# A change to a kernel

A Trainium2 kernel in Tile for eight cores. Each change is traced through the code before it is run; then its result is given, and at the end why.

## The inputs

From the reference program:

~~~python
D_MODEL = 1024
BATCH = 1
SEQ = 2048
DEPTH = 1
HEAD_DIM = 64
SWA_HEADS = 8
SWA_KV_HEADS = 2
SWA_GROUP = SWA_HEADS // SWA_KV_HEADS
WINDOW = 128
ATTN_BLOCK = 128
HG_HEADS = 4
HG_DK = 64
HG_DV = 64
HG_CHUNK = 16
MEM_LEN = 256
MEM_HEADS = 4
N_BUCKETS = 32
MAX_DISTANCE = 128
N_EXPERTS = 16
N_GROUPS = 4
EXPERTS_PER_GROUP = N_EXPERTS // N_GROUPS
TOP_K = 2
D_EXPERT = 512
MOE_BLOCK = 256
LN_EPS = 1e-5
RMS_EPS = 1e-6
ALPHA = (2 * DEPTH) ** 0.25
BETA = (8 * DEPTH) ** -0.25
SPLITS = (SWA_HEADS * HEAD_DIM, SWA_KV_HEADS * HEAD_DIM, SWA_KV_HEADS * HEAD_DIM,
          HG_HEADS * HG_DK, HG_HEADS * HG_DK, HG_HEADS * HG_DV, HG_HEADS * HG_DV,
          MEM_HEADS * HEAD_DIM)
IN_WIDTH = sum(SPLITS)
MIX_WIDTH = SWA_HEADS * HEAD_DIM + HG_HEADS * HG_DV + MEM_HEADS * HEAD_DIM
kernel_name = "hybrid_swa_hgrn2_memory_moe_deepnorm"
_drawn_inputs = setup_float32
def setup_float32(seed: int = 0) -> dict:
    key = jax.random.key(0)
    ks = jax.random.split(key, 20)
    def normal(k, shape, scale):
        return jax.random.normal(k, shape, jnp.float32) * scale
    col_scale = jnp.concatenate([jnp.full((wd,), s, jnp.float32) for wd, s in
                                 zip(SPLITS, (1.0, 1.0, BETA, 1.0, 1.0, BETA, 1.0, 1.0))])
    mem_scale = jnp.concatenate([jnp.ones((MEM_HEADS * HEAD_DIM,), jnp.float32),
                                 jnp.full((MEM_HEADS * HEAD_DIM,), BETA, jnp.float32)])
    return {
        "x": normal(ks[0], (BATCH, SEQ, D_MODEL), 1.0),
        "mem": normal(ks[1], (BATCH, MEM_LEN, D_MODEL), 1.0),
        "w_in": normal(ks[2], (DEPTH, D_MODEL, IN_WIDTH), D_MODEL ** -0.5) * col_scale,
        "b_in": normal(ks[3], (DEPTH, IN_WIDTH), 0.02),
        "w_mem_kv": normal(ks[4], (DEPTH, D_MODEL, 2 * MEM_HEADS * HEAD_DIM), D_MODEL ** -0.5) * mem_scale,
        "attn_sinks": normal(ks[5], (DEPTH, SWA_HEADS), 0.5),
        "rel_bias": normal(ks[6], (N_BUCKETS, SWA_HEADS), 0.5),
        "hgrn_lb_logits": normal(ks[7], (DEPTH, HG_HEADS * HG_DK), 1.0),
        "hgrn_norm": 1.0 + normal(ks[8], (DEPTH, HG_DV), 0.02),
        "w_out": normal(ks[9], (DEPTH, MIX_WIDTH, D_MODEL), MIX_WIDTH ** -0.5 * BETA),
        "ln1_g": 1.0 + normal(ks[10], (DEPTH, D_MODEL), 0.02),
        "ln1_b": normal(ks[11], (DEPTH, D_MODEL), 0.02),
        "w_router": normal(ks[12], (D_MODEL, N_EXPERTS), D_MODEL ** -0.5),
        "router_bias": normal(ks[13], (N_EXPERTS,), 0.01),
        "w_gate": normal(ks[14], (DEPTH, N_EXPERTS, D_MODEL, D_EXPERT), D_MODEL ** -0.5),
        "w_up": normal(ks[15], (DEPTH, N_EXPERTS, D_MODEL, D_EXPERT), D_MODEL ** -0.5),
        "w_down": normal(ks[16], (DEPTH, N_EXPERTS, D_EXPERT, D_MODEL), D_EXPERT ** -0.5 * BETA),
        "ln2_g": 1.0 + normal(ks[17], (DEPTH, D_MODEL), 0.02),
        "ln2_b": normal(ks[18], (DEPTH, D_MODEL), 0.02),
    }
def setup_float32(seed=0):
    import zlib
    import numpy as np
    out = dict(_drawn_inputs(seed))
    spreads = {}
    factors = {'attn_sinks': 8.0, 'hgrn_norm': 5.371, 'ln2_g': 2.879, 'ln2_b': 2.903}
    for name, (base, spread) in spreads.items():
        noise = np.random.default_rng([zlib.crc32(name.encode()), seed]).standard_normal(out[name].shape)
        drawn = base * np.exp(spread * noise) if base else spread * noise
        out[name] = __import__('jax').numpy.asarray(drawn.astype(out[name].dtype))
    for name, factor in factors.items():
        out[name] = (out[name] * factor).astype(out[name].dtype)
    return out
def setup_inputs():
    return {k: jnp.asarray(v).astype(jnp.bfloat16) for k, v in setup_float32(0).items()}
~~~

## The kernel

This version passes the check below. Parts that the changes do not touch are left out, as marked.

~~~python
import math
import ml_dtypes
import numpy as np
import concourse.bass as bass
from concourse import mybir
from concourse.replica_groups import get_cc_xor_peer_info
F32 = mybir.dt.float32
BF16 = mybir.dt.bfloat16
U8 = mybir.dt.uint8
AF = mybir.ActivationFunctionType
OP = mybir.AluOpType
AX = mybir.AxisListType
RG = [list(range(8))]
ALPHA = 2.0 ** 0.25
LN_EPS = 1e-5
RMS_EPS = 1e-6
NEG = -1.0e30
CAP = 32
SUB = CAP // 2
LEVELS = (128, 64, 32, 16)
MESH = ("core_a", "core_b", "hbm")
def input_shard_spec():
    return {
        "w_gate": (None, MESH, None, None),
        "w_up": (None, MESH, None, None),
        "w_down": (None, MESH, None, None),
    }
LATE = 27136
class _Bump:
    def __init__(self, pool, base):
        self.pool, self.cur, self.off = pool, base, {}
    def tile(self, shape, dtype, name, tag=None, bufs=1):
        key = tag or name
        if key not in self.off:
            n = int(np.prod(shape[1:])) * mybir.dt.size(dtype)
            self.off[key] = self.cur
            self.cur += bufs * (-(-n // 32) * 32)
        return self.pool.tile(shape, dtype, name=name, tag=key, bufs=bufs, offset=self.off[key])
def _bucket_onehot():
    d = np.arange(128)
    large = 16 + (np.log(np.maximum(d, 1).astype(np.float32) / np.float32(16)) / math.log(8.0) * 16).astype(np.int32)
    b = np.where(d < 16, d, np.minimum(large, 31))
    oh = np.zeros((32, 128), np.float32)
    oh[b, d] = 1.0
    return oh
def _level_masks():
    s = np.arange(128)[:, None]
    t = np.arange(128)[None, :]
    out = []
    for z in LEVELS:
        h = z // 2
        out.append((s // z == t // z) & (s % z < h) & (t % z >= h))
    out.append((s // 8 == t // 8) & (s <= t))
    return np.stack(out, 1).astype(np.uint8)
def _flags():
    f = np.zeros((8, 128, 16), np.float32)
    for c in range(8):
        f[c, :, 0:8] = (np.arange(8) < c)[None, :]
        f[c, :, 8] = NEG if c == 0 else -NEG
    return f
def kernel(tc, ins, outs):
# ... lines 62 to 64 left out
    def const(arr, name):
        return nc.inline_tensor(np.ascontiguousarray(arr), name=name)
# ... lines 67 to 80 left out
    f_dram = nc.dram_tensor("f_dram", [8, 16384], BF16)
    from contextlib import ExitStack
    ctx = ExitStack()
    with ctx:
        per = ctx.enter_context(tc.sbuf_pool(name="per", bufs=1))
        psum = ctx.enter_context(tc.psum_pool(name="psum", bufs=8))
        def ps(dt=F32):
            if dt == F32:
                return psum.tile([128, 512], F32, name="ps", tag="ps")
            return psum.tile([128, 1024], BF16, name="psb", tag="ps")
        ev = [0]
        def evac(out_ap, in_ap, scale=None):
            ev[0] += 1
            if ev[0] % 2:
                if scale is None:
                    nc.vector.tensor_copy(out_ap, in_ap)
                else:
                    nc.vector.tensor_scalar(out_ap, in_ap, float(scale), None, OP.mult)
            else:
                nc.scalar.activation(out_ap, in_ap, AF.Copy, scale=1.0 if scale is None else float(scale))
        mm = nc.tensor.matmul
        ident = per.tile([128, 128], BF16, name="ident")
        tri = per.tile([128, 128], BF16, name="tri")
        ones = per.tile([128, 384], BF16, name="ones")
        flags = per.tile([128, 16], F32, name="flags")
        xr = per.tile([128, 3, 1024], BF16, name="xr")
        w_out = per.tile([128, 8, 1024], BF16, name="w_out", tag="w_out")
        wg0 = per.tile([128, 8, 512], BF16, name="wg0", tag="wg0")
        wu0 = per.tile([128, 8, 512], BF16, name="wu0", tag="wu0")
        wd0 = per.tile([128, 4, 1024], BF16, name="wd0")
        lnp = per.tile([128, 4, 1024], BF16, name="lnp")
        wrb = per.tile([128, 8, 16], BF16, name="wrb")
        rb = per.tile([128, 16], BF16, name="rb")
        nhalf = per.tile([128, 8], F32, name="nhalf")
        iota = per.tile([128, CAP], BF16, name="iota")
        mix = per.tile([128, 2, 1024], BF16, name="mix")
        nc.scalar.preload_act_table_set("natural_log_exp_and_others")
        nc.vector.memset(ones[:], 1.0)
        nc.vector.memset(nhalf[:], -0.5)
        nc.gpsimd.iota(iota[:], [[1, CAP]], base=0, channel_multiplier=0, allow_small_or_imprecise_dtypes=True)
        x = ins["x"]
        ld = nc.sync.dma_start
        ld(out=ident[:], in_=c_ident[:, :])
        ld(out=xr[:, 1, :], in_=x[0, bass.ds(pid * 256, 128), :])
        ld(out=xr[:, 2, :], in_=x[0, bass.ds(pid * 256 + 128, 128), :])
        arena = ctx.enter_context(tc.sbuf_pool(name="arena", bufs=1))
        lt = _Bump(arena, 0)
        fr = _Bump(arena, LATE)
        bk = _Bump(arena, LATE)
        bx = _Bump(arena, 0)
        w_in = per.tile([128, 8, 2048], BF16, name="w_in", tag="w_in")
        bpad = fr.tile([128, 2048], BF16, name="bpad")
        nc.gpsimd.memset(bpad[:], 0.0)
        nc.gpsimd.dma_start(out=bpad[0:1, :], in_=ins["b_in"][0:1, :])
        w_in_d = ins["w_in"][0, :, :].rearrange("(k p) c -> p k c", p=128)
        def load_win(lo, hi):
            ld(out=w_in[:, :, lo:hi], in_=w_in_d[:, :, lo:hi])
        load_win(1024, 1280)
        oh = fr.tile([32, 128], BF16, name="oh")
        ld(out=oh[:], in_=c_oh[:, :])
        rel = fr.tile([32, 8], BF16, name="rel")
# ... lines 142 to 146 left out
        nw = fr.tile([128, 64], BF16, name="nw")
        ld(out=nw[:], in_=ins["hgrn_norm"][0:1, :].to_broadcast([128, 64]))
        load_win(512, 768)
        swap = fr.tile([128, 128], BF16, name="swap")
        ld(out=swap[:], in_=c_swap[:, :])
        load_win(0, 512)
        masks = fr.tile([128, 5, 128], U8, name="masks")
        ld(out=masks[:], in_=c_mask[:, :, :])
        sink = fr.tile([128, 8], BF16, name="sink")
        ld(out=sink[:], in_=ins["attn_sinks"][0:1, :].to_broadcast([128, 8]))
        load_win(1792, 2048)
        lnr = per.tile([128, 128], BF16, name="lnr")
# ... lines 159 to 162 left out
        wo_own = fr.tile([128, 1024], BF16, name="wo_own")
# ... lines 164 to 166 left out
        alid = per.tile([128, 2, 128], BF16, name="alid")
        ld(out=alid[:], in_=c_alid[:, :, :])
        memr = fr.tile([128, 2, 1024], BF16, name="memr")
        ld(out=memr[:], in_=ins["mem"][0, :, :].rearrange("(t p) d -> p t d", p=128))
        wmem = fr.tile([128, 8, 512], BF16, name="wmem")
        ld(out=wmem[:], in_=ins["w_mem_kv"][0, :, :].rearrange("(k p) c -> p k c", p=128))
        selt = lt.tile([128, 12, 128], BF16, name="selt")
        ld(out=selt[:], in_=c_sel[:, :, :])
        ql = fr.tile([128, 5, 4, 128], BF16, name="ql")
        kl = fr.tile([128, 5, 4, 128], BF16, name="kl")
        nc.gpsimd.memset(ql[:], 0.0)
        nc.gpsimd.memset(kl[:], 0.0)
        kTz = lt.tile([128, 2, 2, 384], BF16, name="kTz")
        nc.gpsimd.memset(kTz[:], 0.0)
        sbd = fr.tile([128, 4, 128], BF16, name="sbd")
        nc.gpsimd.memset(sbd[:], 0.0)
        sc = fr.tile([128, 2, 4, 128], BF16, name="sc")
        nc.gpsimd.memset(sc[:], 0.0)
        mkz = lt.tile([128, 4, 256], BF16, name="mkz")
        nc.gpsimd.memset(mkz[:], 0.0)
        nmb = fr.tile([128, 2, 128], BF16, name="nmb")
# ... lines 188 to 193 left out
        tb = fr.tile([128, 8, 128], BF16, name="tb")
# ... lines 195 to 206 left out
        circ = fr.tile([128, 8, 128], BF16, name="circ")
# ... lines 208 to 211 left out
        xT = per.tile([128, 8, 384], BF16, name="xT")
        for t in (1, 2, 0):
# ... lines 214 to 216 left out
            evac(xT[:, :, t * 128 : (t + 1) * 128], p[:].rearrange("p (k q) -> p k q", k=8))
        def proj_T(o_ap, lhs, lhs_b, lo, hi):
            mm(o_ap, lhsT=lhs_b, rhs=ones[:, 0 : hi - lo] if hi - lo <= 256 else None, start=True, stop=False)
            for k in range(8):
                mm(o_ap, lhsT=lhs(k), rhs=xT[:, k, lo:hi], start=False, stop=(k == 7))
        def proj_R(o_ap, t, lo, hi):
            mm(o_ap, lhsT=ones[:, 0:128], rhs=bpad[:, lo:hi], start=True, stop=False)
            for k in range(8):
                mm(o_ap, lhsT=xT[:, k, t * 128 : (t + 1) * 128], rhs=w_in[:, k, lo:hi], start=False, stop=(k == 7))
        pf = ps()
        for ct in range(2):
            c0 = 1024 + ct * 128
            proj_T(pf[:, ct * 256 : ct * 256 + 256], lambda k: w_in[:, k, c0 : c0 + 128], bpad[:, c0 : c0 + 128], 128, 384)
        fab = fr.tile([128, 512], F32, name="fab", tag="t2", bufs=3)
        lf = fr.tile([128, 512], F32, name="lf")
        lkk = fr.tile([128, 512], F32, name="lkk", tag="t2", bufs=3)
        nc.scalar.activation(fab[:], pf[:], AF.Abs)
        nc.scalar.activation(fab[:], fab[:], AF.Exp, scale=-1.0)
        nc.scalar.activation(fab[:], fab[:], AF.Ln, bias=1.0)
        nc.vector.scalar_tensor_tensor(lf[:], pf[:], 0.0, fab[:], OP.min, OP.subtract)
        nc.vector.tensor_tensor(lkk[:], lf[:], pf[:], OP.subtract)
        nc.vector.tensor_scalar(lf[:], lf[:], -20.0, None, OP.max)
        bcum = fr.tile([128, 4, 128], F32, name="bcum")
        onesf = fr.tile([128, 128], F32, name="onesf")
# ... lines 241 to 245 left out
        kb = fr.tile([128, 4, 128], F32, name="kb")
        nc.vector.tensor_tensor(kb[:], lkk[:].rearrange("p (u t) -> p u t", u=4), bcum[:], OP.subtract)
        pq = ps()
        for ct in range(2):
            c0 = 768 + ct * 128
            proj_T(pq[:, ct * 256 : ct * 256 + 256], lambda k: w_in[:, k, c0 : c0 + 128], bpad[:, c0 : c0 + 128], 128, 384)
        qth = fr.tile([128, 512], F32, name="qth", tag="t2", bufs=3)
        qq = fr.tile([128, 4, 128], F32, name="qq")
# ... lines 254 to 257 left out
        vh = fr.tile([128, 2, 256], BF16, name="vh")
        gs = fr.tile([128, 2, 256], F32, name="gs")
        gth = fr.tile([128, 2, 256], F32, name="gth", tag="t2", bufs=3)
# ... lines 261 to 272 left out
        qT = lt.tile([128, 4, 256], BF16, name="qT")
        vaug = lt.tile([128, 3, 2, 65], BF16, name="vaug")
# ... lines 275 to 296 left out
        gb = per.tile([128, 16], F32, name="gb")
        gbb = per.tile([128, 16], BF16, name="gbb")
# ... lines 299 to 302 left out
        wrf = per.tile([128, 8, 16], F32, name="wrf")
        wr2 = per.tile([128, 8, 32], BF16, name="wr2")
        wra = per.tile([128, 8, 32], BF16, name="wra")
        nc.gpsimd.tensor_tensor(wrf[:], wrb[:], gb[:, 0:8].unsqueeze(2).to_broadcast([128, 8, 16]), OP.mult)
        nc.gpsimd.tensor_copy(wr2[:, :, 0:16], wrf[:])
        nc.gpsimd.tensor_tensor(wr2[:, :, 16:32], wrf[:], wr2[:, :, 0:16], OP.subtract)
        nc.gpsimd.tensor_scalar(wrf[:], wrf[:], ALPHA, None, OP.mult)
        nc.gpsimd.tensor_copy(wra[:, :, 0:16], wrf[:])
        nc.gpsimd.tensor_tensor(wra[:, :, 16:32], wrf[:], wra[:, :, 0:16], OP.subtract)
        def qk_tmp():
            return (
                fr.tile([128, 512], F32, name="qe", tag="qe", bufs=2),
                fr.tile([128, 512], F32, name="ke", tag="ke", bufs=2),
            )
        for li, z in enumerate(LEVELS):
# ... lines 318 to 325 left out
            kev = ke[:, 0:256].rearrange("p (n z) -> p n z", z=h)
            nc.vector.tensor_tensor(qev, bv[:, :, h:z], ref, OP.subtract)
            nc.gpsimd.tensor_tensor(kev, kv[:, :, 0:h], ref, OP.add)
            nc.scalar.activation(qev, qev, AF.Exp)
# ... lines 330 to 337 left out
        ref = bv[:, :, 3:4].to_broadcast([128, 64, 8])
        nc.vector.tensor_tensor(qe[:].rearrange("p (n z) -> p n z", z=8), bv, ref, OP.subtract)
        nc.gpsimd.tensor_tensor(
            ke[:].rearrange("p (n z) -> p n z", z=8), kb[:].rearrange("p u (n z) -> p (u n) z", z=8), ref, OP.add
# ... lines 342 to 347 left out
        qb = fr.tile([128, 4, 128], BF16, name="qb")
# ... lines 349 to 351 left out
        kpe = fr.tile([128, 4, 128], F32, name="kpe", tag="t2", bufs=3)
        kp = fr.tile([128, 4, 128], BF16, name="kp")
        kpe_done = nc.gpsimd.tensor_tensor(kpe[:], kb[:], bcum[:, :, 127:128].to_broadcast([128, 4, 128]), OP.add)
        nc.scalar.activation(kp[:], kpe[:], AF.Exp)
        dd = fr.tile([128, 4], F32, name="dd")
# ... lines 357 to 360 left out
        kpt = fr.tile([128, 4, 128], BF16, name="kpt")
# ... lines 362 to 366 left out
        ud = fr.tile([128, 4, 64], F32, name="ud")
# ... lines 368 to 370 left out
        msg = fr.tile([128, 2, 65], F32, name="msg")
# ... lines 372 to 376 left out
        allmsg = fr.tile([128, 8, 2, 65], F32, name="allmsg")
        with tc.collective(replica_groups=RG, shared_outs=[allmsg[:]], sems=1) as cc:
            (r,) = cc.sems
            inc = cc.remote_dma_broadcast_einops(allmsg[:], msg[:], remote_sem=r, repeat="R p c f -> S p R c f")
            cc.wait_inc(r, inc, acquire=[allmsg[:]])
            sent = cc.last_trigger
        def ld(out, in_):
            i = nc.sync.dma_start(out=out, in_=in_)
            tc.add_manual_dep(
                i.ins, sent.ins.name, mybir.DependencyInfo(mybir.DependencyClass.Sync, mybir.DependencyReason.DATA), reason="after send"
            )
        def load_expert(e, g, u, d):
            ld(out=g, in_=ins["w_gate"][0, e].rearrange("(k p) c -> p k c", p=128))
            ld(out=u, in_=ins["w_up"][0, e].rearrange("(k p) c -> p k c", p=128))
            ld(out=d, in_=ins["w_down"][0, e].rearrange("(k p) c -> p k c", p=128))
        ld(out=w_out[:], in_=ins["w_out"][0, :, :].rearrange("(k p) c -> p k c", p=128))
        load_expert(0, wg0[:], wu0[:], wd0[:])
        for i, nm_ in enumerate(("ln1_g", "ln1_b", "ln2_g", "ln2_b")):
            ld(out=lnp[:, i, :], in_=ins[nm_][0:1, :].to_broadcast([128, 1024]))
        for li in range(5):
            for par in range(2):
# ... lines 398 to 414 left out
        biasc = lt.tile([128, 8, 128], BF16, name="biasc")
        biasp = lt.tile([128, 8, 128], BF16, name="biasp")
        biasp0 = fr.tile([128, 8, 128], BF16, name="biasp0")
        with tc.issue_after(kpe_done.ins):
            nc.gpsimd.affine_select(
                out=biasc[:], in_=circ[:], pattern=[[0, 8], [1, 128]], compare_op=OP.is_ge, fill=NEG, base=0,
# ... lines 421 to 425 left out
            )
        with tc.issue_after(msg_done.ins):
            nc.vector.tensor_scalar(biasp0[:], biasp[:], flags[:, 8:9], None, OP.min)
        mx = fr.tile([128, 2, 12], F32, name="mx")
        esk = lt.tile([128, 2, 8], F32, name="esk")
        nmT = lt.tile([128, 2, 128], BF16, name="nmT")
# ... lines 432 to 447 left out
        dm = fr.tile([128, 8, 2], F32, name="dm")
        fb = flags[:, 0:8].unsqueeze(2).to_broadcast([128, 8, 2])
        nc.vector.scalar_tensor_tensor(dm[:], allmsg[:, :, :, 64], -1.0, fb, OP.add, OP.mult)
        nc.vector.tensor_scalar(dm[:], dm[:], 1.0, None, OP.add)
        for ct in range(2):
# ... lines 453 to 455 left out
        sin = fr.tile([128, 2, 2, 64], F32, name="sin")
# ... lines 457 to 468 left out
        mqT = fr.tile([128, 2, 256], BF16, name="mqT")
# ... lines 470 to 474 left out
        memT = fr.tile([128, 8, 256], BF16, name="memT")
# ... lines 476 to 491 left out
        mva = lt.tile([128, 2, 4, 65], BF16, name="mva")
# ... lines 493 to 501 left out
        woT = fr.tile([128, 8, 128], BF16, name="woT", tag="t2", bufs=3)
# ... lines 503 to 506 left out
        brow = per.tile([128, 16], F32, name="brow")
        csum = per.tile([128, 16], F32, name="csum")
        w2own = fr.tile([128, 32], BF16, name="w2own")
        w2f = fr.tile([128, 3, 16], F32, name="w2f")
# ... lines 511 to 524 left out
        nc.gpsimd.tensor_copy(w2own[:, 0:16], w2f[:, 0, :])
        nc.gpsimd.tensor_tensor(w2own[:, 16:32], w2f[:, 0, :], w2own[:, 0:16], OP.subtract)
        w2all = per.tile([128, 8, 32], BF16, name="w2all")
        with tc.collective(replica_groups=RG, shared_outs=[w2all[:]], sems=1) as cc:
            (r,) = cc.sems
            inc = cc.remote_dma_broadcast_einops(w2all[:], w2own[:], remote_sem=r, repeat="R p f -> S p R f")
            cc.wait_inc(r, inc, acquire=[w2all[:]])
# ... lines 532 to 542 left out
        hsq = fr.tile([128, 2, 256], F32, name="hsq", tag="t2", bufs=3)
        hms = fr.tile([128, 2, 4], F32, name="hms")
        ho = fr.tile([128, 2, 256], F32, name="ho", tag="t2", bufs=3)
# ... lines 546 to 579 left out
        rec = lt.tile([128, 2, 12], F32, name="rec")
        pm = lt.tile([128, 2, 4, 256], BF16, name="pm")
        prs = {}
        def swa_probs(b, g):
            pr = lt.tile([128, 2, 4, 128], BF16, name="pr", tag="pr", bufs=3)
# ... lines 585 to 616 left out
        def mem_probs(ct):
            for kt in range(2):
                p = ps()
                for h2 in range(2):
                    h = ct * 2 + h2
                    o = p[:, h2 * 256 : h2 * 256 + 256]
                    mm(o, lhsT=mkz[:, h, kt * 128 : kt * 128 + 128], rhs=mqT[:, ct, :], start=True, stop=False)
                    mm(o, lhsT=selt[:, 8 + h, :], rhs=nmT[:].rearrange("p b q -> p (b q)"), start=False, stop=True)
                nc.scalar.activation(pm[:, kt, ct * 2 : ct * 2 + 2, :].rearrange("p h q -> p (h q)"), p[:], AF.Exp)
# ... lines 626 to 647 left out
        w2 = per.tile([128, 8, 2048], BF16, name="w2", tag="w_in")
        wg = [wg0[:], w2[:, :, 0:512]]
        wu = [wu0[:], w2[:, :, 512:1024]]
        wd = [wd0[:], w2[:, 0:4, 1024:2048]]
        load_expert(1, wg[1], wu[1], wd[1])
        mixT = bk.tile([128, 8, 256], BF16, name="mixT")
        st = bk.tile([128, 2, 2, 6], F32, name="st")
        ag = bk.tile([128, 2, 3], F32, name="ag")
        zb = bk.tile([128, 2, 1024], BF16, name="zb")
        lg = bk.tile([128, 2, 16], F32, name="lg")
        raw = bk.tile([128, 2, 2, 16], F32, name="raw")
        sg = bk.tile([128, 2, 16], F32, name="sg")
        se = bk.tile([128, 2, 16], F32, name="se")
        hi = bk.tile([128, 2, 4, 2], F32, name="hi")
        lo = bk.tile([128, 2, 4, 2], F32, name="lo")
        m1 = bk.tile([128, 2, 4], F32, name="m1")
        m2 = bk.tile([128, 2, 4], F32, name="m2")
        t1 = bk.tile([128, 2, 4], F32, name="t1")
        gm = bk.tile([128, 2], F32, name="gm")
        isb = bk.tile([128, 2, 4], F32, name="isb")
        mk = bk.tile([128, 2, 16], F32, name="mk")
        mkb = bk.tile([128, 2, 16], BF16, name="mkb")
        gw = bk.tile([128, 2, 16], F32, name="gw")
        gsum = bk.tile([128, 2], F32, name="gsum")
        pos = bk.tile([128, 2, 16], F32, name="pos")
        posb = bk.tile([128, 2, 16], BF16, name="posb")
        ohd = bk.tile([128, 2, 2, 8, CAP], BF16, name="ohd")
        ohw = bk.tile([128, 2, 2, 2, 8, SUB], BF16, name="ohw")
        recv = [bk.tile([128, 8, 2, 8, CAP], BF16, name=f"recv{b}") for b in range(2)]
        x1 = bk.tile([128, 1024], F32, name="x1")
        xh = bk.tile([128, 2, 2, 1024], BF16, name="xh")
        pn = [None, None]
        def ln_rstd(b):
            nc.vector.bn_aggr(ag[:, b, 0:2], st[:, b])
            nc.vector.tensor_scalar(ag[:, b, 1:2], ag[:, b, 1:2], LN_EPS, None, OP.add)
            nc.gpsimd.tensor_tensor(ag[:, b, 1:2], ag[:, b, 1:2], nhalf[:, 0:1], OP.pow)
        def mix_T(b):
            for c, e in ((0, nc.vector.tensor_copy), (1, nc.scalar.copy)):
                p = ps(BF16)
                for k in range(4):
                    kk = (k + 4 * (1 - c)) if b else k + 4 * c
                    nc.tensor.transpose(p[:, k * 128 : (k + 1) * 128], mix[:, b, kk * 128 : kk * 128 + 128], ident[:])
                k0 = 4 * (1 - c) if b else 4 * c
                e(mixT[:, k0 : k0 + 4, b * 128 : (b + 1) * 128], p[:, 0:512].rearrange("p (k q) -> p k q", k=4))
        def mix_residual(b):
            pn[b] = [ps(), ps()]
            for n in range(2):
                for h in range(2):
                    mm(pn[b][n][:], lhsT=alid[:, h, :], rhs=xr[:, 1 + b, n * 512 : n * 512 + 512], start=(h == 0), stop=False)
        def logits(b):
            pl = ps()
            for k in range(8):
                mm(pl[:, 0:32], lhsT=xT[:, k, 128 + b * 128 : 256 + b * 128], rhs=wra[:, k, :], start=(k == 0), stop=False)
            for k in range(8):
                mm(pl[:, 0:32], lhsT=mixT[:, k, b * 128 : b * 128 + 128], rhs=w2all[:, k, :], start=False, stop=(k == 7))
            nc.scalar.copy(raw[:, b], pl[:, 0:32].rearrange("p (h e) -> p h e", h=2))
            nc.vector.tensor_tensor(lg[:, b, :], raw[:, b, 0, :], raw[:, b, 1, :], OP.add)
        def out_proj(b, n):
            for k in range(8):
                mm(
                    pn[b][n][:], lhsT=mixT[:, k, b * 128 : b * 128 + 128], rhs=w_out[:, k, n * 512 : n * 512 + 512],
                    start=False, stop=(k == 7),
                )
            nc.vector.bn_stats(st[:, b, n, :], pn[b][n][:])
        def route(b):
            ln_rstd(b)
            nc.vector.tensor_scalar(ag[:, b, 0:1], ag[:, b, 0:1], -1.0, None, OP.mult)
            nc.vector.scalar_tensor_tensor(lg[:, b, :], csum[:], ag[:, b, 0:1], lg[:, b, :], OP.mult, OP.add)
            nc.vector.scalar_tensor_tensor(lg[:, b, :], lg[:, b, :], ag[:, b, 1:2], brow[:], OP.mult, OP.add)
            nc.scalar.activation(lg[:, b, :], lg[:, b, :], AF.Tanh, scale=0.5)
            nc.vector.tensor_scalar(sg[:, b], lg[:, b], 0.5, 0.5, OP.mult, OP.add)
            nc.vector.tensor_tensor(se[:, b], sg[:, b], rb[:], OP.add)
            s4 = se[:, b].rearrange("p (g i) -> p g i", i=4)
            nc.vector.tensor_tensor(hi[:, b], s4[:, :, 0:2], s4[:, :, 2:4], OP.max)
            nc.vector.tensor_tensor(lo[:, b], s4[:, :, 0:2], s4[:, :, 2:4], OP.min)
            nc.vector.tensor_tensor(m1[:, b], hi[:, b, :, 0], hi[:, b, :, 1], OP.max)
            nc.vector.tensor_tensor(t1[:, b], hi[:, b, :, 0], hi[:, b, :, 1], OP.min)
            nc.vector.tensor_tensor(m2[:, b], lo[:, b, :, 0], lo[:, b, :, 1], OP.max)
            nc.vector.tensor_tensor(m2[:, b], m2[:, b], t1[:, b], OP.max)
            nc.vector.tensor_tensor(t1[:, b], m1[:, b], m2[:, b], OP.add)
# ... lines 728 to 732 left out
        def normed(b):
            nc.vector.tensor_tensor(ag[:, b, 2:3], ag[:, b, 0:1], ag[:, b, 1:2], OP.mult)
            for n in range(2):
                nc.scalar.activation(
                    zb[:, b, n * 512 : n * 512 + 512], pn[b][n][:], AF.Identity, scale=ag[:, b, 1:2], bias=ag[:, b, 2:3]
                )
        def positions(b):
            p = ps()
            mm(p[:, 0:16], lhsT=tri[:], rhs=mkb[:, b, :], start=True, stop=True)
            nc.vector.scalar_tensor_tensor(pos[:, b], p[:, 0:16], 1.0, mkb[:, b, :], OP.add, OP.mult)
            nc.vector.tensor_scalar(posb[:, b], pos[:, b], -1.0, None, OP.add)
            for el in range(2):
                posv = posb[:, b, :].rearrange("p (s e) -> p e s", e=2)
                nc.vector.tensor_tensor(
                    ohd[:, b, el], iota[:].unsqueeze(1).to_broadcast([128, 8, CAP]),
                    posv[:, el].unsqueeze(2).to_broadcast([128, 8, CAP]), OP.is_equal,
                )
        def dispatch(b):
            send = bk.tile([128, 8, 2, 8, CAP], BF16, name=f"send{b}", tag="snd", bufs=2)
            for d in range(8):
# ... lines 753 to 760 left out
                else:
                    nc.vector.tensor_scalar(send[:, :, :, d], pv, gb[:, d : d + 1], gb[:, 8 + d : 9 + d], OP.mult, OP.add)
            with tc.collective(replica_groups=RG, shared_outs=[recv[b][:]], sems=1) as cc:
                (r,) = cc.sems
                inc = cc.remote_dma_broadcast_einops(
                    recv[b][:], send[:], remote_sem=r, rearrange="R p S e d c -> S p R e d c"
# ... lines 767 to 772 left out
            nc.vector.tensor_scalar(gw[:, b], gw[:, b], gsum[:, b : b + 1], None, OP.mult)
            with tc.issue_after(sent.ins):
                for el in range(2):
                    gwv = gw[:, b, :].rearrange("p (s e) -> p e s", e=2)
# ... lines 777 to 779 left out
                    )
                nc.gpsimd.tensor_tensor(x1[:], zb[:, b, :], lnp[:, 0, :], OP.mult)
                nc.gpsimd.tensor_tensor(x1[:], x1[:], lnp[:, 1, :], OP.add)
                nc.gpsimd.tensor_scalar(x1[:], x1[:], ALPHA, None, OP.mult)
                nc.gpsimd.tensor_copy(xh[:, b, 0, :], x1[:])
                nc.gpsimd.tensor_tensor(xh[:, b, 1, :], x1[:], xh[:, b, 0, :], OP.subtract)
        mix_T(0)
        mix_residual(0)
# ... lines 788 to 790 left out
        logits(0)
        with tc.high_priority():
            route(0)
        last = swa_probs(1, 1)
        swa_out(1, 0)
        mem_out(1)
        mix_residual(1)
        with tc.issue_after(last.ins):
            normed(0)
        positions(0)
        swa_out(1, 1)
        mix_T(1)
        dispatch(0)
        out_proj(1, 0)
        out_proj(1, 1)
        logits(1)
        route(1)
        normed(1)
        cmx = bk.tile([128, 1], F32, name="cmx")
        call = bk.tile([128, 8, 1], F32, name="call")
        cmi = bk.tile([128, 1], mybir.dt.int32, name="cmi")
        def count_slots():
            p = ps()
            mm(p[:, 0:32], lhsT=ones[:, 0:128], rhs=mkb[:].rearrange("p b e -> p (b e)"), start=True, stop=True)
            nc.vector.tensor_reduce(cmx[:], p[:, 0:32], AX.X, OP.max)
            with tc.collective(replica_groups=RG, shared_outs=[call[:]], sems=1) as cc:
                (r,) = cc.sems
                inc = cc.remote_dma_broadcast_einops(call[:], cmx[:], remote_sem=r, repeat="R p c -> S p R c")
                cc.wait_inc(r, inc, acquire=[call[:]])
        def fullest():
            nc.vector.tensor_reduce(cmi[:], call[:].rearrange("p r c -> p (r c)"), AX.X, OP.max)
            return nc.values_load(cmi[0:1, 0:1], min_val=0, max_val=128)
        comb = bk.tile([128, 2, 2, 2, 128], BF16, name="comb")
        hT = [bk.tile([128, 4, 2, 2, 8, SUB], BF16, name=f"hT{el}") for el in range(2)]
        sil = bk.tile([128, 2, 256], F32, name="sil")
        yrecv = [[bx.tile([128, 2, 1024], BF16, name=f"yrecv{b}{el}") for el in range(2)] for b in range(2)]
        nsil = [0]
        def up(el, b, ms):
            for m in ms:
                pg = ps()
                pp = ps()
                for p, wt in ((pg, wg[el]), (pp, wu[el])):
                    for k in range(8):
                        mm(
                            p[:, 0:256], lhsT=wt[:, k, m * 128 : m * 128 + 128], rhs=recv[b][:, :, el, k, :],
                            start=(k == 0), stop=(k == 7),
                        )
                sl = sil[:, nsil[0] % 2]
                nsil[0] += 1
                nc.scalar.activation(sl, pg[:, 0:256], AF.Silu)
                nc.vector.tensor_tensor(
                    hT[el][:, m, b].rearrange("p q s a -> p s q a"),
                    sl.rearrange("p (s q a) -> p s q a", s=8, a=SUB),
                    pp[:, 0:256].rearrange("p (s q a) -> p s q a", s=8, a=SUB), OP.mult
                )
        def comb_T(b):
            p = ps(BF16)
            for el in range(2):
                for hf in range(2):
                    i = el * 2 + hf
                    nc.tensor.transpose(p[:, i * 128 : (i + 1) * 128], ohw[:, b, el, hf].rearrange("p s a -> p (s a)"), ident[:])
            evac(comb[:, b].rearrange("p e q t -> p (e q t)"), p[:, 0:512])
        def down(el, b):
            ysend = bk.tile([128, 2, 1024], BF16, name=f"ys{el}{b}", tag="ys", bufs=2)
            for hf in range(2):
                for n in range(2):
                    p = ps()
                    for m in range(4):
                        mm(
                            p[:], lhsT=hT[el][:, m, b, hf].rearrange("p s a -> p (s a)"),
                            rhs=wd[el][:, m, n * 512 : n * 512 + 512], start=(m == 0), stop=(m == 3),
                        )
                    evac(ysend[:, hf, n * 512 : n * 512 + 512], p[:])
            yr = yrecv[b][el]
            with tc.collective(replica_groups=RG, shared_outs=[yr[:]], sems=1) as cc:
                (r,) = cc.sems
                inc = cc.remote_dma_broadcast_einops(yr[:], ysend[:], remote_sem=r, rearrange="R (S a) b c -> S (R a) b c")
                cc.wait_inc(r, inc, acquire=[yr[:]])
        def residual(b, first=False, last=False):
            for n in range(2):
                for h in range(2):
                    mm(
                        pn[b][n][:], lhsT=ident[:], rhs=xh[:, b, h, n * 512 : n * 512 + 512], start=(first and h == 0),
                        stop=(last and h == 1),
                    )
        def combine(b, el, first=False, last=False):
            for n in range(2):
                for hf in range(2):
                    mm(
                        pn[b][n][:], lhsT=comb[:, b, el, hf, :], rhs=yrecv[b][el][:, hf, n * 512 : n * 512 + 512],
                        start=(first and hf == 0), stop=(last and hf == 1),
                    )
        ob = bx.tile([128, 2, 1024], BF16, name="ob")
        fin = [
            per.tile([128, 8, 1024], BF16, name="fin0", tag="w_out"),
            per.tile([128, 8, 512], BF16, name="fin1", tag="wg0"),
            per.tile([128, 8, 512], BF16, name="fin2", tag="wu0"),
        ]
        fpc = [fin[0][:, :, 0:512], fin[0][:, :, 512:1024], fin[1][:], fin[2][:]]
        def finish(b):
            so = [fin[0][:]] if b == 0 else [fin[1][:], fin[2][:]]
            with tc.collective(replica_groups=RG, shared_outs=so, sems=2, stream=f"out{b}") as cc:
                for n in range(2):
                    nc.vector.bn_stats(st[:, b, n, :], pn[b][n][:])
                ln_rstd(b)
                nc.vector.tensor_scalar(ag[:, b, 0:1], ag[:, b, 0:1], -1.0, None, OP.mult)
                for n in range(2):
                    lo = n * 512
                    rt = bx.tile([128, 512], F32, name="res", tag="res", bufs=2)
                    t = rt[:]
                    nc.vector.scalar_tensor_tensor(t, pn[b][n][:], ag[:, b, 0:1], lnp[:, 2, lo : lo + 512], OP.add, OP.mult)
                    nc.vector.scalar_tensor_tensor(
                        ob[:, b, lo : lo + 512], t, ag[:, b, 1:2], lnp[:, 3, lo : lo + 512], OP.mult, OP.add
                    )
                    f = fpc[b * 2 + n]
                    r = cc.sems[n]
                    ov = out[0, :, :].rearrange("(r t p) c -> t p r c", p=128, t=2)[b][:, :, lo : lo + 512]
                    for arm in tc.SwitchCoreId([mybir.EngineType.Pool, mybir.EngineType.SP], n=128):
                        rank = arm.logical % 8
                        if rank:
                            to = get_cc_xor_peer_info(arm.logical, rank)
                            cc.remote_dma(
                                f[:, rank, :], ob[:, b, lo : lo + 512], remote_sem=r, pid=to.peer_pid,
                                routing_id=to.peer_routing_id, dma_engine_mask=to.peer_dma_mask,
                            )
                        else:
                            if n == 0:
                                cc.wait_entry_barrier(synchronizes=so)
                            inc = 0
                            for rr in range(1, 8):
                                inc += bin(get_cc_xor_peer_info(arm.logical + rr, rr).peer_dma_mask).count("1")
                            cc.wait_inc(r, inc, acquire=[f])
                            nc.sync.dma_start(out=ov[:, 0, :], in_=ob[:, b, lo : lo + 512])
                            nc.sync.dma_start(out=ov[:, 1:8, :], in_=f[:, 1:8, :])
        def spill(count):
            fb = _Bump(arena, bk.off["snd"])
            fx = _Bump(arena, bk.off["x1"])
            fm = _Bump(arena, bk.off["mixT"])
            with tc.If(count > CAP):
                with tc.For_i(0, 3, 1):
                    nc.vector.tensor_scalar(posb[:], posb[:], -float(CAP), None, OP.add)
                    for b in range(2):
                        for el in range(2):
                            foh = fb.tile([128, 8, CAP], BF16, name="foh")
                            fow = fb.tile([128, 2, 8, SUB], BF16, name="fow")
                            fsend = fb.tile([128, 8, 8, CAP], BF16, name="fsend")
                            frecv = fb.tile([128, 8, 8, CAP], BF16, name="frecv")
                            fh = fb.tile([128, 4, 2, 8, SUB], BF16, name="fh")
                            fsil = fb.tile([128, 256], F32, name="fsil")
                            fys = fb.tile([128, 2, 1024], BF16, name="fys")
                            fyr = fm.tile([128, 2, 1024], BF16, name="fyr")
                            fct = fx.tile([128, 2, 128], BF16, name="fct")
                            ftm = fx.tile([128, 512], F32, name="ftm")
                            pv = posb[:, b, :].rearrange("p (s e) -> p e s", e=2)[:, el]
                            gv = gw[:, b, :].rearrange("p (s e) -> p e s", e=2)[:, el]
                            nc.vector.tensor_tensor(
                                foh[:], iota[:].unsqueeze(1).to_broadcast([128, 8, CAP]),
                                pv.unsqueeze(2).to_broadcast([128, 8, CAP]), OP.is_equal,
                            )
                            nc.vector.tensor_tensor(
                                fow[:].rearrange("p q s a -> p s q a"), foh[:].rearrange("p s (q a) -> p s q a", q=2),
                                gv.unsqueeze(2).unsqueeze(3).to_broadcast([128, 8, 2, SUB]), OP.mult,
                            )
                            for d in range(8):
                                p = ps()
                                mm(
                                    p[:, 0:256], lhsT=zb[:, b, d * 128 : d * 128 + 128], rhs=foh[:].rearrange("p s c -> p (s c)"),
                                    start=True, stop=True,
                                )
                                nc.vector.tensor_scalar(
                                    fsend[:, :, d], p[:, 0:256].rearrange("p (s c) -> p s c", s=8), gb[:, d : d + 1],
                                    gb[:, 8 + d : 9 + d], OP.mult, OP.add,
                                )
                            with tc.collective(replica_groups=RG, shared_outs=[frecv[:]], sems=1) as cc:
                                (r,) = cc.sems
                                inc = cc.remote_dma_broadcast_einops(
                                    frecv[:], fsend[:], remote_sem=r, rearrange="R p S d c -> S p R d c"
                                )
                                cc.wait_inc(r, inc, acquire=[frecv[:]])
                            for m in range(4):
                                pg = ps()
                                pp = ps()
                                for p, wt in ((pg, wg[el]), (pp, wu[el])):
                                    for k in range(8):
                                        mm(
                                            p[:, 0:256], lhsT=wt[:, k, m * 128 : m * 128 + 128], rhs=frecv[:, :, k, :],
                                            start=(k == 0), stop=(k == 7),
                                        )
                                nc.scalar.activation(fsil[:], pg[:, 0:256], AF.Silu)
                                nc.vector.tensor_tensor(
                                    fh[:, m].rearrange("p q s a -> p s q a"), fsil[:].rearrange("p (s q a) -> p s q a", s=8, a=SUB),
                                    pp[:, 0:256].rearrange("p (s q a) -> p s q a", s=8, a=SUB), OP.mult,
                                )
                            for hf in range(2):
                                for n in range(2):
                                    p = ps()
                                    for m in range(4):
                                        mm(
                                            p[:], lhsT=fh[:, m, hf].rearrange("p s a -> p (s a)"),
                                            rhs=wd[el][:, m, n * 512 : n * 512 + 512], start=(m == 0), stop=(m == 3),
                                        )
                                    nc.vector.tensor_copy(fys[:, hf, n * 512 : n * 512 + 512], p[:])
                            with tc.collective(replica_groups=RG, shared_outs=[fyr[:]], sems=1) as cc:
                                (r,) = cc.sems
                                inc = cc.remote_dma_broadcast_einops(fyr[:], fys[:], remote_sem=r, rearrange="R (S a) b c -> S (R a) b c")
                                cc.wait_inc(r, inc, acquire=[fyr[:]])
                            p = ps(BF16)
                            for hf in range(2):
                                nc.tensor.transpose(p[:, hf * 128 : hf * 128 + 128], fow[:, hf].rearrange("p s a -> p (s a)"), ident[:])
                            nc.vector.tensor_copy(fct[:].rearrange("p q t -> p (q t)"), p[:, 0:256])
                            for n in range(2):
                                p = ps()
                                for hf in range(2):
                                    mm(
                                        p[:], lhsT=fct[:, hf, :], rhs=fyr[:, hf, n * 512 : n * 512 + 512],
                                        start=(hf == 0), stop=(hf == 1),
                                    )
                                xv = xh[:, b, :, n * 512 : n * 512 + 512]
                                nc.vector.tensor_tensor(ftm[:], p[:], xv[:, 0], OP.add)
                                nc.vector.tensor_tensor(ftm[:], ftm[:], xv[:, 1], OP.add)
                                nc.vector.tensor_copy(xv[:, 0], ftm[:])
                                nc.vector.tensor_tensor(xv[:, 1], ftm[:], xv[:, 0], OP.subtract)
        up(0, 0, range(4))
        positions(1)
        count_slots()
        up(1, 0, range(2))
        dispatch(1)
        up(1, 0, range(2, 4))
        comb_T(0)
        down(0, 0)
        down(1, 0)
        up(0, 1, range(4))
        spill(fullest())
        pn[0] = [ps(), ps()]
        combine(0, 0, first=True)
        combine(0, 1)
        residual(0, last=True)
        finish(0)
        up(1, 1, range(4))
        comb_T(1)
        down(0, 1)
        down(1, 1)
        pn[1] = [ps(), ps()]
        residual(1, first=True)
        combine(1, 0)
        combine(1, 1, last=True)
        front_order.__exit__(None, None, None)
        finish(1)
~~~

## The check

Each version is built for the chip and then run in the instruction-level simulator with its race detector on. The run must end, and the outputs must be finite and agree with the reference within bounds. A version can fail by a data race, a semaphore race, a deadlock, NaN or inf, wrong values, a read of memory that it has not written, or a refusal by the build. The simulator fills memory that was never written with NaN and refuses most reads of bytes that still belong to an earlier tile. Tile gives a tile its slot at its first write; tiles of one tag take their slots in the order in which the code first writes them, while other ready work may be reordered; a deadlock over slots is found when the kernel is built. The race detector takes semaphore waits and drains, with what follows from them, as order. Queue order serves between TensorE's matmuls and transposes, except in the row-tile case below; on another engine it does not order a compute instruction's write after an earlier compute instruction's read, whatever the distance. It also counts as data races, when nothing orders them, two engines on one PSUM bank and 32-partition quadrant, reads included; two matmuls from different row tiles of one tiling mode into one bank and quadrant; and two Pool instructions in which different Q7 cores both read or both write the same 16 partitions, the cores being counted from each operand's start partition. A wait on an engine's compute instruction covers its earlier compute instructions. Most reads of SBUF or PSUM bytes last written under another tensor's name are refused, padding included.

## Change 1, to the kernel above

~~~diff
--- before.py
+++ after.py
@@ -881,24 +881,25 @@
                         start=(first and hf == 0), stop=(last and hf == 1),
                     )
         ob = bx.tile([128, 2, 1024], BF16, name="ob")
+        fz = _Bump(arena, bk.off["snd"])
         fin = [
             per.tile([128, 8, 1024], BF16, name="fin0", tag="w_out"),
-            per.tile([128, 8, 512], BF16, name="fin1", tag="wg0"),
-            per.tile([128, 8, 512], BF16, name="fin2", tag="wu0"),
+            fz.tile([128, 8, 512], BF16, name="fin1"),
+            fz.tile([128, 8, 512], BF16, name="fin2"),
         ]
         fpc = [fin[0][:, :, 0:512], fin[0][:, :, 512:1024], fin[1][:], fin[2][:]]
-        def finish(b):
+        def finish(b, src, stream):
             so = [fin[0][:]] if b == 0 else [fin[1][:], fin[2][:]]
-            with tc.collective(replica_groups=RG, shared_outs=so, sems=2, stream=f"out{b}") as cc:
+            with tc.collective(replica_groups=RG, shared_outs=so, sems=2, stream=stream) as cc:
                 for n in range(2):
-                    nc.vector.bn_stats(st[:, b, n, :], pn[b][n][:])
+                    nc.vector.bn_stats(st[:, b, n, :], src[n])
                 ln_rstd(b)
                 nc.vector.tensor_scalar(ag[:, b, 0:1], ag[:, b, 0:1], -1.0, None, OP.mult)
                 for n in range(2):
                     lo = n * 512
                     rt = bx.tile([128, 512], F32, name="res", tag="res", bufs=2)
                     t = rt[:]
-                    nc.vector.scalar_tensor_tensor(t, pn[b][n][:], ag[:, b, 0:1], lnp[:, 2, lo : lo + 512], OP.add, OP.mult)
+                    nc.vector.scalar_tensor_tensor(t, src[n], ag[:, b, 0:1], lnp[:, 2, lo : lo + 512], OP.add, OP.mult)
                     nc.vector.scalar_tensor_tensor(
                         ob[:, b, lo : lo + 512], t, ag[:, b, 1:2], lnp[:, 3, lo : lo + 512], OP.mult, OP.add
                     )
@@ -923,9 +924,14 @@
                             nc.sync.dma_start(out=ov[:, 0, :], in_=ob[:, b, lo : lo + 512])
                             nc.sync.dma_start(out=ov[:, 1:8, :], in_=f[:, 1:8, :])
         def spill(count):
-            fb = _Bump(arena, bk.off["snd"])
-            fx = _Bump(arena, bk.off["x1"])
-            fm = _Bump(arena, bk.off["mixT"])
+            fb = _Bump(arena, bk.off["recv0"])
+            fa = _Bump(arena, bk.off["hT0"])
+            fm = _Bump(arena, bk.off["ys"])
+            with tc.If(count > CAP):
+                acc = fa.tile([128, 2, 1024], F32, name="acc")
+                for b in range(2):
+                    for n in range(2):
+                        nc.vector.tensor_copy(acc[:, b, n * 512 : n * 512 + 512], pn[b][n][:])
             with tc.If(count > CAP):
                 with tc.For_i(0, 3, 1):
                     nc.vector.tensor_scalar(posb[:], posb[:], -float(CAP), None, OP.add)
@@ -937,10 +943,9 @@
                             frecv = fb.tile([128, 8, 8, CAP], BF16, name="frecv")
                             fh = fb.tile([128, 4, 2, 8, SUB], BF16, name="fh")
                             fsil = fb.tile([128, 256], F32, name="fsil")
-                            fys = fb.tile([128, 2, 1024], BF16, name="fys")
+                            fys = fm.tile([128, 2, 1024], BF16, name="fys")
                             fyr = fm.tile([128, 2, 1024], BF16, name="fyr")
-                            fct = fx.tile([128, 2, 128], BF16, name="fct")
-                            ftm = fx.tile([128, 512], F32, name="ftm")
+                            fct = fb.tile([128, 2, 128], BF16, name="fct")
                             pv = posb[:, b, :].rearrange("p (s e) -> p e s", e=2)[:, el]
                             gv = gw[:, b, :].rearrange("p (s e) -> p e s", e=2)[:, el]
                             nc.vector.tensor_tensor(
@@ -1005,11 +1010,10 @@
                                         p[:], lhsT=fct[:, hf, :], rhs=fyr[:, hf, n * 512 : n * 512 + 512],
                                         start=(hf == 0), stop=(hf == 1),
                                     )
-                                xv = xh[:, b, :, n * 512 : n * 512 + 512]
-                                nc.vector.tensor_tensor(ftm[:], p[:], xv[:, 0], OP.add)
-                                nc.vector.tensor_tensor(ftm[:], ftm[:], xv[:, 1], OP.add)
-                                nc.vector.tensor_copy(xv[:, 0], ftm[:])
-                                nc.vector.tensor_tensor(xv[:, 1], ftm[:], xv[:, 0], OP.subtract)
+                                av = acc[:, b, n * 512 : n * 512 + 512]
+                                nc.vector.tensor_tensor(av, p[:], av, OP.add)
+                for b in range(2):
+                    finish(b, [acc[:, b, n * 512 : n * 512 + 512] for n in range(2)], f"spill{b}")
         up(0, 0, range(4))
         positions(1)
         count_slots()
@@ -1020,12 +1024,11 @@
         down(0, 0)
         down(1, 0)
         up(0, 1, range(4))
-        spill(fullest())
         pn[0] = [ps(), ps()]
         combine(0, 0, first=True)
         combine(0, 1)
         residual(0, last=True)
-        finish(0)
+        finish(0, [t[:] for t in pn[0]], "out0")
         up(1, 1, range(4))
         comb_T(1)
         down(0, 1)
@@ -1035,4 +1038,5 @@
         combine(1, 0)
         combine(1, 1, last=True)
         front_order.__exit__(None, None, None)
-        finish(1)
+        finish(1, [t[:] for t in pn[1]], "out1")
+        spill(fullest())
~~~

### Trace

1. Hunks in order.
 - (a) `fin1` and `fin2` leave tags wg0/wu0 of `per` and go to `fz`, a bump over the arena at `bk.off["snd"]`.
 - (b) `finish(b, src, stream)` takes its input slices and its stream name as arguments.
 - (c) `spill` places `fb` at recv0, `fa` at hT0 and `fm` at ys. A first `tc.If` copies the four pn banks into `acc`, F32 [128,2,1024].
 - (d) `fys` moves to `fm`, `fct` to `fb`; `ftm` goes.
 - (e) The loop adds into `acc` instead of `xh`, and the branch ends with two `finish` calls on streams spill0 and spill1.
 - (f) `spill(fullest())` moves from before `pn[0]` to the very end.

2. Hunk (a): do the keys exist and do the bytes fit? `dispatch(0)` is called above the definition of `fin`, so its `bk.tile(..., tag="snd", bufs=2)` has set the offset. One send is 8·2·8·32·2 = 8192 B, two are 16384. `fin1` is 8·512·2 = 8192 and `fin2` the same, so the pair fills snd exactly and stops before cmx.

3. Is a send still wanted when `fin1` arrives? send0 and send1 are read by the remote DMAs of `dispatch(0)` and `dispatch(1)`, both traced before `finish(1)`. The first write to `fin1` is a peer's `cc.remote_dma`. That follows the entry barrier of the collective opened with `shared_outs=so`, so = fin1, fin2, so this core's readiness rests on the overlapped tiles being released. A release depends on all accessors, the sending DMA among them. Part of `dispatch` is left out, but its collective names `send[:]` as source in a printed line. The new tenant therefore comes after the old one.

4. Why (a) matters for (f): the spill at the end reads `wg[el]`, `wu[el]` and `wd[el]`. Before, `finish(1)` would have put fin1 and fin2 on wg0 and wu0. Now those tags have no second tenant, so wg0 and wu0 hold expert 0 to the end. `w2` holds expert 1 and has no successor. `fin0` still sits on w_out, which the spill does not read.

5. Hunk (c), spaces. `fb`: foh 512, fow 512, fsend 4096, frecv 4096, fh 2048, fsil 1024, fct 512 = 12800 B. recv0 and recv1 are adjacent, 8192 each, 16384 in all, so `x1` is not reached. `acc` is 2·1024·4 = 8192; hT0 and hT1 are 4·2·2·8·16·2 = 4096 each and adjacent, so `sil` is not reached. `fm`: fys 4096 + fyr 4096 against ys, two buffers of 4096. All exact or smaller. The key "ys" is created by `down(0, 0)`, which is traced before `spill`.

6. Are those hosts dead by then? recv is last read in `up(1, 1, ...)`, hT in `down(1, 1)`, ys by the last broadcast; all are traced earlier. The spill still reads `zb`, `gw`, `posb`, `iota` and `gb`. Their offsets lie before recv0 or in `per`, and none is under fb, fa, fm or fz. `call` and `cmi` follow snd and are untouched.

7. Hunk (f) and PSUM. pn[0] now lives from `combine(0, 0, first=True)` to the first If. Is there a slot deadlock? Eight slots; pn[0] holds two. `up(1, 1)` writes eight tiles, at most two per m, each freed by the Silu or the multiply. `comb_T(1)` takes one and `down` eight, one at a time. Then pn[1] takes two. Six slots turn over for the middle and no released slot waits on the spill. Four are held at the first If, whose copies need no new slot; after it all eight are available to the loop, which needs two at once.

8. Are the values right? `acc` receives pn[b], which holds residual plus both experts' combines, all groups closed by `last=True`. `finish` only reads `src[n]`; its writes go to st, ag, res, ob, fin and out. So pn is intact at the copy. Loop trips: posb falls by 32, 64, 96; each trip's `is_equal` picks ranks 32–63, 64–95, 96–127. For each b and el `acc` gains the combine product once. After trip three, `finish` normalises `acc`. The old path added to `xh`, a split pair; the sum is the same, held in fp32.

9. Operand rules: `tensor_tensor(av, p[:], av, OP.add)` has one PSUM input and one SBUF input, which satisfies the Trainium skill's PSUM limit of one PSUM tensor input for VectorE. `bn_stats` on `acc` and the `scalar_tensor_tensor` over acc and lnp read SBUF from partition 0, the same quadrant. The four copies into acc are PSUM to SBUF fp32. No GpSimd operand is in PSUM.

10. Who writes `acc` before its first read? The first If, under the same condition as the second, with the same `count`. Either both bodies run or neither does. `count` comes from a maximum over `call`, gathered from all eight cores, so every core takes the same branch and no collective inside is left one-sided.

11. Second use of fin, ob and `out` in the branch. `fin[0]` is read by `nc.sync.dma_start(out=ov[:, 1:8, :], in_=f[:, 1:8, :])` of the first `finish(0)`, and peers write it again under spill0. The entry barrier on `so` stands between. `out` is written twice by SP DMAs. The Trainium skill says DMAs on one queue are not ordered in completion, so this needs a wait between them. The tracking of write-after-write covers it if DRAM is tracked, and no printed line shows otherwise. It arises only when some count exceeds 32: mean 128·2/16 = 16 per block and expert, so an overflow needs double the mean.

12. Nesting: `finish` puts `tc.SwitchCoreId` and a collective inside `tc.If`. The old spill already had collectives inside If and For. An arm switch inside If is new; the printed lines show no rule against it. The two added collectives ask for two semaphores each (`sems=2`), a small count. `front_order` is defined in left-out lines; `spill` stands outside it, as `finish(1)` does.

13. Weighing: space, lifetimes, slots and arithmetic all close. What remains open is the arm switch inside the conditional, and the double write of `out` if the branch runs. The riskiest new access is the peers' write of fin1/fin2 over the send buffers, closed by the entry barrier of the collective opened with `shared_outs=so`. The forecast is a pass, with a build refusal or hang around the nested collective as the main alternative.

Verdict before the run: it passes the check (chance of passing: 69 in 100).

### Result

The version passed the check.

## Why change 1 passed

A near version deadlocked:

~~~text
concourse.bass_interp.DeadlockException: Deadlock detected!
Tile ps_2634 (needed by I-2610, BassTileLoopBlock from kernel.py::935) is waiting for a slot of tag 'ps' (without tag= or offset=, a tile's tag is its name) of pool 'psum' (bufs=8); only 4 of that tag's slots are held (by ps_1710, ps_1711, ps_2221, ps_2222), but this control-flow block can't start until as many are free as its body uses.
If the tiles on a line above must be live at the same time, raise bufs= for their tag or give some of them another tag.
[cut]
~~~

From that version to this one:

~~~diff
--- before.py
+++ after.py
@@ -933,4 +933,5 @@
                     for n in range(2):
                         nc.vector.tensor_copy(acc[:, b, n * 512 : n * 512 + 512], pn[b][n][:])
+            with tc.If(count > CAP):
                 with tc.For_i(0, 3, 1):
                     nc.vector.tensor_scalar(posb[:], posb[:], -float(CAP), None, OP.add)
~~~

The riskiest place was PSUM at the spill. `spill(fullest())` now stands after `finish(1, ...)`, so the four banks of `pn[0]` and `pn[1]` are still live when the overflow path begins, because the copies into `acc` read them.

The near version had those copies and `with tc.For_i(0, 3, 1):` under one `tc.If(count > CAP)`. Its message gives the rule for the waiting loop: this control-flow block could not start until as many slots were free as its body uses. Tag `ps` has `bufs=8` and four slots were held (`ps_1710`, `ps_1711`, `ps_2221`, `ps_2222`, by count and place likely the four `pn` tiles). The waiting block is a `BassTileLoopBlock`. The loop body takes `ps()` many times, so with four held it stayed waiting for a slot; it demands more than the four that were free, and the exact number is not printed.

The added second `with tc.If(count > CAP):` closes the copying block before the loop. The last reads of `pn` then lie in a finished block, the four slots can be released, and the loop's block finds all eight. Both blocks test the same `count`, so `acc` is written whenever the loop reads it. For the rest, `fin1` and `fin2` moved off `wg0` and `wu0`, so the experts' weights survive to the late spill.

On a chip. No chip run of this version is shown, and a pass in the simulator leaves that open.

The trace in hindsight. The forecast was right. Step 7 reached the deciding place: four slots held at the first If, none needed by its copies, eight free after it. It did not name the block-level slot rule, and said only that the loop "needs two at once"; the near run shows that four free slots did not let the loop's block start. Step 10 settled the repeated condition. Step 3 rested partly on left-out lines of `dispatch`, step 12 on left-out lines for `front_order`. Recounted, the space figures hold: fb 12800 of 16384, `acc` 8192, fin pair 16384. The pass settles the build doubt over an arm switch inside `tc.If`. Whether the overflow branch ran, and so the second write of `out`, is not shown. Step 7's "needs two at once" is false as a count of the slots the loop must find free: four were free in the near run and its block still could not start, so it asks for more than four.

To carry over. When a Tile change moves a loop or conditional to a point where earlier PSUM tiles are still live, compare the slots still held when that block starts with what its whole body uses, and check whether the last reads of the held tiles fall in an earlier block.
